# A change to a kernel

A Trainium2 kernel in Tile for eight cores. Each change is traced through the code before it is run; then its result is given, and at the end why.

## The reference

~~~python
import jax, jax.numpy as jnp
from jax import lax
import numpy as np
D_MODEL = 2048
BATCH = 1
SEQ = 256
DEPTH = 1
CHUNK = 64
N_META = 16
D_MIX = D_MODEL
D_POOL = D_MIX // 2
POOL_WINDOWS = (2, 4, 8, 16)
N_POOL_GROUPS = len(POOL_WINDOWS)
POOL_GROUP = D_POOL // N_POOL_GROUPS
D_ATT = D_MIX - D_POOL
HEAD_DIM = 128
N_HEADS = D_ATT // HEAD_DIM
D_IN = D_POOL + 3 * D_ATT + N_HEADS
D_FF = ((8 * D_MODEL // 3 + 255) // 256) * 256
Q_BLOCK = 128
EPS = 1e-6
kernel_name = "hymba_pool_fox_macaron_block"
def rmsnorm(x, g):
    xf = x.astype(jnp.float32)
    y = xf * lax.rsqrt(jnp.mean(xf * xf, axis=-1, keepdims=True) + EPS)
    return (y * g.astype(jnp.float32)).astype(x.dtype)
def swiglu(x, w_gate, w_up, w_down):
    return (jax.nn.silu(x @ w_gate) * (x @ w_up)) @ w_down
def pool_mixer(p, pool_w, pool_scale):
    B, L, _ = p.shape
    pg = p.reshape(B, L, N_POOL_GROUPS, POOL_GROUP)
    c = jnp.cumsum(pg.astype(jnp.float32), axis=1)
    c = jnp.pad(c, ((0, 0), (1, 0), (0, 0), (0, 0)))
    win = jnp.array(POOL_WINDOWS, dtype=jnp.int32)
    end = jnp.arange(1, L + 1, dtype=jnp.int32)[:, None]
    start = jnp.maximum(end - win[None, :], 0)
    gidx = jnp.arange(N_POOL_GROUPS, dtype=jnp.int32)[None, :]
    window_sum = c[:, end, gidx] - c[:, start, gidx]
    count = (end - start).astype(jnp.float32)[None, :, :, None]
    pooled = (window_sum / count - pg.astype(jnp.float32)).astype(p.dtype)
    mixed = jnp.einsum('blgc,gcd->blgd', pooled, pool_w)
    return mixed.reshape(B, L, D_POOL) * pool_scale
def fox_attention(q, k, v, log_f):
    B, L, H, Dh = q.shape
    scale = 1.0 / np.sqrt(Dh).astype(np.float32)
    cum = jnp.cumsum(log_f, axis=-1)
    n_blocks = -(-L // Q_BLOCK)
    Lp = n_blocks * Q_BLOCK
    qp = jnp.pad(q, ((0, 0), (0, Lp - L), (0, 0), (0, 0)))
    cqp = jnp.pad(cum, ((0, 0), (0, 0), (0, Lp - L)))
    qb = qp.reshape(B, n_blocks, Q_BLOCK, H, Dh).transpose(1, 0, 2, 3, 4)
    cqb = cqp.reshape(B, H, n_blocks, Q_BLOCK).transpose(2, 0, 1, 3)
    kpos = jnp.arange(L, dtype=jnp.int32)
    def one_block(args):
        qi, cqi, bi = args
        qpos = bi * Q_BLOCK + jnp.arange(Q_BLOCK, dtype=jnp.int32)
        s = jnp.einsum('bqhd,bkhd->bhqk', qi, k).astype(jnp.float32) * scale
        s = s + (cqi[:, :, :, None] - cum[:, :, None, :])
        s = jnp.where(qpos[:, None] >= kpos[None, :], s, -jnp.inf)
        pr = jax.nn.softmax(s, axis=-1)
        return jnp.einsum('bhqk,bkhd->bqhd', pr.astype(v.dtype), v)
    out = lax.map(one_block, (qb, cqb, jnp.arange(n_blocks, dtype=jnp.int32)))
    out = out.transpose(1, 0, 2, 3, 4).reshape(B, Lp, H * Dh)
    return out[:, :L]
def setup_float32(seed: int = 0) -> dict:
    key = jax.random.key(0)
    ks = jax.random.split(key, 20)
    f32 = jnp.float32
    def nrm(k, shape, s):
        return jax.random.normal(k, shape, f32) * s
    def gain(k, shape):
        return 1.0 + 0.05 * jax.random.normal(k, shape, f32)
    return {
        "x": jax.random.normal(ks[0], (BATCH, SEQ, D_MODEL), f32),
        "meta_tokens": nrm(ks[1], (N_META, D_MODEL), 1.0),
        "ffn1_norm": gain(ks[2], (DEPTH, D_MODEL)),
        "ffn1_w_gate": nrm(ks[3], (DEPTH, D_MODEL, D_FF), D_MODEL ** -0.5),
        "ffn1_w_up": nrm(ks[4], (DEPTH, D_MODEL, D_FF), D_MODEL ** -0.5),
        "ffn1_w_down": nrm(ks[5], (DEPTH, D_FF, D_MODEL), D_FF ** -0.5),
        "mix_norm": gain(ks[6], (DEPTH, D_MODEL)),
        "w_in": nrm(ks[7], (DEPTH, D_MODEL, D_IN), D_MODEL ** -0.5),
        "b_forget": jax.random.uniform(ks[8], (DEPTH, N_HEADS), f32, minval=1.0, maxval=5.0),
        "q_norm": gain(ks[9], (DEPTH, HEAD_DIM)),
        "k_norm": gain(ks[10], (DEPTH, HEAD_DIM)),
        "pool_w": nrm(ks[11], (DEPTH, N_POOL_GROUPS, POOL_GROUP, POOL_GROUP), POOL_GROUP ** -0.5),
        "pool_scale": 1.0 + 0.1 * jax.random.normal(ks[12], (DEPTH, D_POOL), f32),
        "w_out": nrm(ks[13], (DEPTH, D_MIX, D_MODEL), D_MIX ** -0.5),
        "ffn2_norm": gain(ks[14], (DEPTH, D_MODEL)),
        "ffn2_w_gate": nrm(ks[15], (DEPTH, D_MODEL, D_FF), D_MODEL ** -0.5),
        "ffn2_w_up": nrm(ks[16], (DEPTH, D_MODEL, D_FF), D_MODEL ** -0.5),
        "ffn2_w_down": nrm(ks[17], (DEPTH, D_FF, D_MODEL), D_FF ** -0.5),
    }
def reference_float32(x, meta_tokens, ffn1_norm, ffn1_w_gate, ffn1_w_up, ffn1_w_down, mix_norm, w_in,
              b_forget, q_norm, k_norm, pool_w, pool_scale, w_out, ffn2_norm, ffn2_w_gate,
              ffn2_w_up, ffn2_w_down):
    B = x.shape[0]
    meta = jnp.broadcast_to(meta_tokens[None].astype(x.dtype), (B, N_META, D_MODEL))
    h = jnp.concatenate([meta, x], axis=1)
    L = h.shape[1]
    for i in range(DEPTH):
        h = h + 0.5 * swiglu(rmsnorm(h, ffn1_norm[i]), ffn1_w_gate[i], ffn1_w_up[i], ffn1_w_down[i])
        u = rmsnorm(h, mix_norm[i])
        z = u @ w_in[i]
        o = D_POOL
        p = z[..., :o]
        q = z[..., o:o + D_ATT].reshape(B, L, N_HEADS, HEAD_DIM)
        k = z[..., o + D_ATT:o + 2 * D_ATT].reshape(B, L, N_HEADS, HEAD_DIM)
        v = z[..., o + 2 * D_ATT:o + 3 * D_ATT].reshape(B, L, N_HEADS, HEAD_DIM)
        f_logit = z[..., o + 3 * D_ATT:]
        pool_out = pool_mixer(p, pool_w[i], pool_scale[i])
        q = rmsnorm(q, q_norm[i])
        k = rmsnorm(k, k_norm[i])
        log_f = jax.nn.log_sigmoid(f_logit.astype(jnp.float32) + b_forget[i].astype(jnp.float32))
        att_out = fox_attention(q, k, v, log_f.transpose(0, 2, 1))
        mix = jnp.concatenate([pool_out, att_out.astype(pool_out.dtype)], axis=-1)
        h = h + mix @ w_out[i]
        h = h + 0.5 * swiglu(rmsnorm(h, ffn2_norm[i]), ffn2_w_gate[i], ffn2_w_up[i], ffn2_w_down[i])
    return h[:, N_META:]
_drawn_inputs = setup_float32
def setup_float32(seed=0):
    import zlib
    import numpy as np
    out = dict(_drawn_inputs(seed))
    spreads = {}
    factors = {'q_norm': 6.121, 'k_norm': 6.045, 'ffn2_norm': 3.357}
    for name, (base, spread) in spreads.items():
        noise = np.random.default_rng([zlib.crc32(name.encode()), seed]).standard_normal(out[name].shape)
        drawn = base * np.exp(spread * noise) if base else spread * noise
        out[name] = __import__('jax').numpy.asarray(drawn.astype(out[name].dtype))
    for name, factor in factors.items():
        out[name] = (out[name] * factor).astype(out[name].dtype)
    return out
def setup_inputs():
    return {k: jnp.asarray(v).astype(jnp.bfloat16) for k, v in setup_float32(0).items()}
def reference(**inputs):
    out = reference_float32(**{k: v.astype(jnp.float32) for k, v in inputs.items()})
    return jax.tree.map(lambda v: v.astype(jnp.bfloat16), out)
~~~

## The kernel

This version passes the check below. Parts that the changes do not touch are left out, as marked.

~~~python
import ml_dtypes
import numpy as np
import concourse.bass as bass
import concourse.tile as tile
from concourse import masks, mybir
BF = mybir.dt.bfloat16
F32 = mybir.dt.float32
AF = mybir.ActivationFunctionType
OP = mybir.AluOpType
ET = mybir.EngineType
CORES = ("core_a", "core_b", "hbm")
GROUPS = [list(range(8))]
D = 2048
T = 272
NM = 16
S = 256
FF = 704
EPS = 1e-6
BIG = 1e30
KT = 16
HO = (0, 144)
HW = (144, 128)
LN_EXP = "natural_log_exp_and_others"
SILU = "silu_and_others"
def input_shard_spec():
    return {
# ... lines 27 to 32 left out
        "w_out": (None, None, CORES),
    }
def _tables():
    bf = ml_dtypes.bfloat16
    q = np.arange(128)[:, None]
    k = np.arange(T)[None, :]
    mask = np.zeros((128, 144 + T), np.float32)
# ... lines 40 to 46 stand in the diff
            t = j + NM
            full[core, t - w + 1 : t + 1, j] += 1.0 / w
            full[core, t, j] -= 1.0
# ... lines 50 to 55 stand in the diff
    band[:, 0:16, 2] = full[:, 128:144, 128:256]
    band[:, :, 3] = full[:, 144:272, 128:256]
    return mask.astype(bf), band.astype(bf), sel
def kernel(tc, ins, outs):
    nc = tc.nc
    with tc.manual_schedule(engines={ET.PE, ET.Activation, ET.DVE, ET.SP}):
        _body(tc, nc, ins, outs[0])
def _body(tc, nc, ins, out):
    pe, dve, act, pool, sp = nc.tensor, nc.vector, nc.scalar, nc.gpsimd, nc.sync
    pid = sp.partition_id()
    mask, band, sel = _tables()
    d_mask = nc.inline_tensor(mask, name="mask_tab")
    d_band = nc.inline_tensor(band, name="band_tab")
    d_sel = nc.inline_tensor(sel, name="sel_tab")
    SYNC = mybir.DependencyInfo(mybir.DependencyClass.Sync, mybir.DependencyReason.DATA)
    last = []
    def wload(o, i, after=None, depth=3, q=None):
        x = (q or sp).dma_start(out=o, in_=i)
        if depth and len(last) >= depth:
            tc.add_manual_dep(x.ins, last[-depth].ins.name, SYNC, reason="pace")
        if after is not None:
            tc.add_manual_dep(x.ins, after.ins.name, SYNC, reason="turn")
        last.append(x)
    def sload(o, i):
        sp.dma_start(out=o, in_=i)
    with (
        tc.sbuf_pool(name="sb", bufs=1) as sb,
        tc.sbuf_pool(name="wk", bufs=2) as wk,
        tc.psum_pool(name="ps", bufs=6) as ps,
        tc.psum_pool(name="pt", bufs=2) as pt,
    ):
        xrow = sb.tile([128, 2, D], BF, name="xrow", tag="late")
        xmeta = sb.tile([16, D], BF, name="xmeta", tag="lateh")
        nrm = sb.tile([16, 128], BF, name="nrm")
        xv = ins["x"][0].rearrange("(b p) d -> p b d", p=128)
        def load_x(c, q=None):
            cs = slice(c * 512, c * 512 + 512)
            wload(xrow[:, :, cs], xv[:, :, cs], depth=0, q=q)
        load_x(0, act)
# ... lines 95 to 102 stand in the diff
        ones = sb.tile([128, 128], BF, name="ones")
        dve.memset(ones[:], 1.0)
        onesf = sb.tile([128, 128], F32, name="onesf")
# ... lines 106 to 112 stand in the diff
        sq1 = sb.tile([128, 9], BF, name="sq1")
        dve.memset(sq1[:], 0.0)
        dve.memset(sq1[:, 8:9], 1.0)
        gu = {}
        def gu_tiles(n):
            gu[n] = [sb.tile([128, 4, 2 * FF], BF, name=f"{n}_gu{c}", tag=f"wgu{c}") for c in range(4)]
            g = ins[n + "_w_gate"][0].rearrange("(k p) f -> p k f", p=128)
            u = ins[n + "_w_up"][0].rearrange("(k p) f -> p k f", p=128)
            return g, u
        g1_, u1_ = gu_tiles("ffn1")
        def load_gu(n, gv, uv, c, grp, depth):
            t = gu[n][c]
            kd = slice(c * 4, c * 4 + 4)
            if grp == 0:
                wload(t[:, :, 320:FF], gv[:, kd, 320:FF], depth=depth)
                wload(t[:, :, FF + 320 :], uv[:, kd, 320:FF], depth=depth)
            else:
                wload(t[:, :, FF : FF + 320], uv[:, kd, 0:320], depth=depth)
                wload(t[:, :, 0:320], gv[:, kd, 0:320], depth=depth)
# ... lines 132 to 155 left out
        wd1h = sb.tile([64, D], BF, name="wd1h", tag="wd1h")
        wd1v = ins["ffn1_w_down"][0]
        wload(wd1h[:], wd1v[640:704])
        for j in (3, 4, 0, 1, 2):
            wload(wd1[:, j], wd1v[j * 128 : j * 128 + 128])
# ... lines 161 to 165 left out
        def load_dn(n, tiles):
            w = ins[n + "_w_down"][0].rearrange("(r f) c -> f r c", r=8)
            for j in range(5):
                wload(tiles[0][:, j], w[j * 128 : j * 128 + 128])
# ... lines 170 to 176 stand in the diff
        bandt = sb.tile([128, 4, 128], BF, name="bandt")
        sload(bandt[:], d_band[bass.ds(pid, 1), :, :, :].rearrange("o p b t -> p (o b) t"))
# ... lines 179 to 185 stand in the diff
        pe.transpose(p0[:], nrm[:], ident[0:16, 0:16])
        dve.tensor_copy(gT[:], p0[:])
        xT = sb.tile([128, KT, T], BF, name="xT", tag="xT")
        p0 = pt.tile([128, KT, 16], BF, name="pmeta", tag="t")
        for k in range(KT):
            pe.transpose(p0[:, k, :], xmeta[:, k * 128 : k * 128 + 128], ident[0:16, 0:16])
# ... lines 192 to 197 stand in the diff
                pe.transpose(p[:, 128:256], xrow[:, 1, ks], ident)
                warmup(fill)
                if k % 2 == 0:
                    dve.tensor_scalar(xT[:, k, 16:], p[:], gT[:, k : k + 1], None, op0=OP.mult)
                else:
                    act.activation(xT[:, k, 16:], p[:], AF.Copy, scale=gT[:, k : k + 1])
# ... lines 204 to 208 left out
        accA = []
        def mm_chunk(c, ks=range(4)):
            for k in (c * 4 + i for i in ks):
# ... lines 212 to 239 stand in the diff
            dg = wk.tile([128, 128], F32, name="dg", tag=("z", "rr", "sc")[idx], bufs=1)
            dve.tensor_scalar(dg[0:n_, 0:n_], ident[0:n_, 0:n_], ssq[0:n_, idx : idx + 1], None, op0=OP.mult)
            pe.matmul(prb[:, col : col + n_], onesf[0:n_, :], dg[0:n_, 0:n_], start=True, stop=True)
        dve.tensor_copy(rb1[:], prb[:])
        mm_chunk(3, range(1, 4))
        lo, hi = slice(0, 64), slice(64, 128)
        def proj(n, col, rhs, W, ks=range(KT), p=None):
            if p is None:
                p = ps.tile([128, W], F32, name="pgu", tag="acc")
            for k in ks:
                pe.matmul(p[:], gu[n][k // 4][:, k % 4, col : col + 128], rhs(k), start=k == ks_first, stop=k == ks_last)
            return p
        ks_first, ks_last = 0, KT - 1
        def sw(cc, dst, src, sem):
# ... lines 254 to 260 stand in the diff
            o = side * 4352 + (m * 1152 if h == 0 else 2304 + m * 1024)
            return hidr[:, o : o + 8 * HW[h]].rearrange("p (r t) -> p r t", r=8)
        hgA = sb.tile([128, 2, 8, 144], BF, name="hgA")
        hgB = sb.tile([128, 2, 8, 128], BF, name="hgB")
        hgh = (hgA, hgB)
        stA = sb.tile([72, 144], F32, name="stA")
        stB = sb.tile([72, 128], F32, name="stB")
        sth = (stA, stB)
        class Glu:
            def __init__(self, cc, rb, W, off, sems, nm):
                self.cc, self.rb, self.W, self.off, self.sems, self.nm = cc, rb, W, off, sems, nm
# ... lines 272 to 281 left out
            def up(self, i, p):
                dve.tensor_tensor(self._u(i)[hi], p[lo], self.rb[lo], op=OP.mult)
                dve.tensor_tensor(self._u(i + 1)[lo], p[hi], self.rb[hi], op=OP.mult)
            def mixed(self, p):
                self.g[5] = wk.tile([128, self.W], BF, name=f"gh{self.nm}", tag="gh", bufs=2)
                dve.tensor_tensor(self.g[5][lo], p[lo], self.rb[lo], op=OP.mult)
                dve.tensor_tensor(self._u(0)[lo], p[hi], self.rb[hi], op=OP.mult)
            def make(self, i, o):
                n_ = 128 if i < 5 else 64
                s1 = wk.tile([128, self.W], BF, name="s1", tag="s1")
                act.activation(s1[0:n_], self.g[i][0:n_], AF.Silu)
                dve.tensor_tensor(o[0:n_], s1[0:n_], self.u[i][0:n_], op=OP.mult)
            def send(self, i):
                n_ = 128 if i < 5 else 64
                hm = wk.tile([128, self.W], BF, name="hm", tag="hm", bufs=3)
                self.make(i, hm)
# ... lines 298 to 304 stand in the diff
        gc = sb.tile([128, 16], F32, name="gc")
        gqk = sb.tile([128, 1], F32, name="gqk")
        bcol = sb.tile([128, 1], F32, name="bcol")
        wi = sb.tile([128, 4, KT, 128], BF, name="wi", tag="late")
        wid = ins["w_in"][0].rearrange("(k p) f -> p k f", p=128)
        hm1 = sb.tile([128, 6, T], BF, name="hm1")
        with tc.collective(replica_groups=GROUPS, shared_outs=[hidr[:], hidh[:], hgA[:], hgB[:], stA[:], stB[:]], sems=12) as cc:
            sems = cc.sems
            x1 = lambda k: xT[:, k, :]
            G = Glu(cc, rb1, T, 0, None, "1")
# ... lines 315 to 323 left out
            G.up(0, proj("ffn1", ucol(0), x1, T))
            G.gate(0, proj("ffn1", gcol(0), x1, T))
            G.make(0, hm1[:, 0, :])
            for m in range(2):
                ms = slice(m * 128, m * 128 + 128)
                p = pt.tile([128, T], BF, name="ptx", tag="t")
                pe.transpose(p[:, 0:16], xslm[:, ms], ident[0:16, 0:16])
                pe.transpose(p[:, 16:144], xsl[:, 0, ms], ident)
                pe.transpose(p[:, 144:272], xsl[:, 1, ms], ident)
                act.copy(h0T[:, m, :], p[:])
            G.up(1, proj("ffn1", ucol(1), x1, T))
            G.gate(1, proj("ffn1", gcol(1), x1, T))
            G.make(1, hm1[:, 1, :])
# ... lines 337 to 342 stand in the diff
                    wload(wi[:, c, k8], wid[:, k8, bass.ds(pid * 128 + col, 128)])
# ... lines 344 to 354 stand in the diff
                banks = [ps.tile([128, nb, W], F32, name=f"pd{h}{m}", tag="acc") for _ in range(0, 8, nb)]
                snd = xchg(0, h, m)
                full = (3, 4, 0, 1, 2)
                def one(d, j):
                    o = banks[d // nb][:, d % nb, :]
                    col = slice(d * 256 + m * 128, d * 256 + m * 128 + 128)
                    final = d % nb == nb - 1 or d == 7
                    if j < 5:
                        pe.matmul(o, wd1[:, j, col], hm1[:, j, cs], start=False, stop=final and j == full[-1])
                    else:
                        pe.matmul(o, wd1h[:, col], hm1[0:64, 5, cs], start=d % nb == 0, stop=False)
                def evac(b):
                    lo_, hi_ = b * nb, min(8, b * nb + nb)
                    src = banks[b][:, 0 : hi_ - lo_, :]
                    if b == 1:
                        act.copy(snd[:, lo_:hi_], src)
                    else:
                        dve.tensor_copy(snd[:, lo_:hi_], src)
                for d in range(8):
                    one(d, 5)
                if (h, m) == (0, 0):
                    for part in (full[0:4], full[4:]):
                        for d in range(8):
                            for j in part:
                                one(d, j)
                    for b in range(len(banks)):
                        evac(b)
                else:
                    for b in range(len(banks)):
                        for d in range(b * nb, min(8, b * nb + nb)):
# ... lines 385 to 390 stand in the diff
                cc.wait_inc(sem, inc, acquire=[dst])
            def sum1(h, m):
                p = pt.tile([128, HW[h]], F32, name="psum1", tag="t")
                rcv = xchg(1, h, m)
                for r in range(8):
                    pe.matmul(p[:], ident, rcv[:, r, :], start=r == 0, stop=r == 7)
# ... lines 397 to 406 stand in the diff
                for m in range(2):
                    pe.matmul(p[:], wf[:, m, :], hgs[:, m, cs], start=m == 0, stop=False)
                for m in range(2):
                    pe.matmul(p[:], sq1[:], sqs[:, m, cs], start=False, stop=m == 1)
                sts = wk.tile([9, HW[h]], F32, name="sts", tag="sts")
                act.copy(sts[:], p[:])
                inc = cc.remote_dma_broadcast_einops(sth[h][:], sts[:], remote_sem=sems[8 + 3 * h], repeat="R p f -> S (R p) f")
                cc.wait_inc(sems[8 + 3 * h], inc, acquire=[sth[h][:]])
                return cc.last_trigger
            down1(0, 0)
            down1(0, 1)
# ... lines 418 to 435 stand in the diff
            cum = sb.tile([128, T], F32, name="cum")
            vp = sb.tile([128, 3, 2, 128], BF, name="vp")
            ex = sb.tile([128, 64, 128], BF, name="ex", tag="wd1")
# ... lines 439 to 454 stand in the diff
                rb = sb.tile([128, W], F32, name=f"rb2{h}")
                act.activation(rb[:], p[:, 0, :], AF.Ln, scale=1.0 / D, bias=epst[:, 0:1])
                act.activation(rb[:], rb[:], AF.Exp, scale=-0.5)
                rb2[h] = rb
                fl = wk.tile([128, W], F32, name="fl", tag="fl", bufs=1)
                dve.tensor_tensor(fl[:], p[:, 1, :], rb[:], op=OP.mult)
                return fl
            def forget(h, fl):
                W = HW[h]
                cs = slice(HO[h], HO[h] + W)
                fa = wk.tile([128, W], F32, name="fa", tag="fa", bufs=1)
                act.activation(fa[:], fl[:], AF.Abs, bias=bcol[:, 0:1])
                act.activation(fa[:], fa[:], AF.Exp, scale=-1.0)
# ... lines 468 to 473 stand in the diff
                nk = 144 if h == 0 else T
                mk = maskt[:, 0:144] if h == 0 else maskt[:, 144:]
                bias = sb.tile([128, nk], F32, name=f"bias{h}")
# ... lines 477 to 500 stand in the diff
                t = wk.tile([128, 2, W], BF, name="vpT", tag="vpT")
                dve.tensor_tensor(t[:], zz[h, 1][:], rb2[h][:].unsqueeze(1).to_broadcast([128, 2, W]), op=OP.mult)
                return t
            def vp2(h, t):
                p = pt.tile([128, 4, 128], BF, name="pvt", tag="t")
                for c in range(2):
                    pe.transpose(p[:, c, :], t[:, c, 0:128], ident)
                    if h == 0:
                        pe.transpose(p[0:16, 2 + c, :], t[:, c, 128:144], ident)
                act.copy(vp[:, 2 * h], p[:, 0:2])
                if h == 0:
                    act.copy(vp[0:16, 1], p[0:16, 2:4])
            def pooled(h):
                p = pt.tile([128, 128], F32, name="ppool", tag="t")
                if h == 0:
                    pe.matmul(p[:], vp[:, 0, 1, :], bandt[:, 0], start=True, stop=False)
                    pe.matmul(p[:], vp[0:16, 1, 1, :], bandt[0:16, 1], start=False, stop=True)
                else:
                    pe.matmul(p[:], vp[0:16, 1, 1, :], bandt[0:16, 2], start=True, stop=False)
                    pe.matmul(p[:], vp[:, 2, 1, :], bandt[:, 3], start=False, stop=True)
                po = wk.tile([128, 128], BF, name="pooled", tag="pooled")
                act.copy(po[:], p[:])
                sw(cc2, mixr[:, h, 0], po[:], s2[h])
# ... lines 524 to 537 left out
            def probT(h, pb_):
                p = pt.tile([128, 3, 128], BF, name="ppt", tag="t")
                t = wk.tile([128, 3, 128], BF, name="prT", tag="prT")
                pe.transpose(p[:, 0, :], pb_[:, 0:128], ident)
                if h == 1:
                    pe.transpose(p[:, 1, :], pb_[:, 144:272], ident)
                pe.transpose(p[0:16, 2, :], pb_[:, 128:144], ident)
                dve.tensor_copy(t[:, 0 : 1 + h], p[:, 0 : 1 + h])
                act.copy(t[0:16, 2], p[0:16, 2])
                return t
            def attend(h, t):
                p = pt.tile([128, 128], F32, name="po", tag="t")
                pe.matmul(p[:], vp[:, 0, 0, :], t[:, 0], start=True, stop=False)
                if h == 1:
                    pe.matmul(p[:], vp[:, 2, 0, :], t[:, 1], start=False, stop=False)
                pe.matmul(p[:], vp[0:16, 1, 0, :], t[0:16, 2], start=False, stop=True)
# ... lines 554 to 618 stand in the diff
                for m in range(2):
                    pe.matmul(p[:], ones[:, 0:1], sq2[:, m, cs], start=m == 0, stop=m == 1)
                sts = wk.tile([1, 128], F32, name="sts2", tag="sts2")
                act.copy(sts[:], p[:])
                inc = cc2.remote_dma_broadcast_einops(st2[:, h], sts[:], remote_sem=s2[6 + 3 * h], repeat="R p f -> S (R p) f")
                cc2.wait_inc(s2[6 + 3 * h], inc, acquire=[st2[:, h]])
            def rstd3(h):
                rb = sb.tile([128, 128], F32, name=f"rb3{h}")
                p = pt.tile([128, 128], F32, name="prs2", tag="t")
                pe.matmul(p[:], onesf[0:8, :], st2[:, h], start=True, stop=True)
# ... lines 629 to 640 stand in the diff
            load_dn("ffn2", wd2)
            wout(0, 0, 1)
# ... lines 643 to 653 stand in the diff
            fin2(1, 1)
            stat2(1)
        fin = sb.tile([128, 2, 8, 256], BF, name="fin", tag="xT")
        with tc.collective(replica_groups=GROUPS, shared_outs=[hidr[:], hidh[:], fin[:]], sems=14) as cc3:
            s3 = cc3.sems
            rstd3(0)
            identf = sb.tile([128, 128], F32, name="identf")
            dve.tensor_copy(identf[:], ident)
            h2n = sb.tile([128, 2, 256], F32, name="h2n")
            def resid(h):
                p = pt.tile([128, 256], F32, name="ph2", tag="t")
                for m in range(2):
                    pe.transpose(p[:, m * 128 : m * 128 + 128], h2T[:, m, h * 128 : h * 128 + 128], identf[:])
# ... lines 667 to 670 left out
            for h in range(2):
                xs = lambda k: h2g[:, h, k % 2, k // 2, :]
                cols = (("u", 2), ("g", 3), ("u", 3), ("g", 4), ("u", 4))
                acc = [ps.tile([128, 128], F32, name="pgu", tag="acc") for _ in cols]
# ... lines 675 to 711 left out
~~~

## The check

Each version is built for the chip and then run in the instruction-level simulator with its race detector on. The run must end, and the outputs must be finite and agree with the reference within bounds. A version can fail by a data race, a semaphore race, a deadlock, NaN or inf, wrong values, a read of memory that it has not written, or a refusal by the build. The simulator fills memory that was never written with NaN and refuses most reads of bytes that still belong to an earlier tile. Tile gives a tile its slot at its first write; tiles of one tag take their slots in the order in which the code first writes them, while other ready work may be reordered; a deadlock over slots is found when the kernel is built.

## Change 1, to the kernel above

~~~diff
--- before.py
+++ after.py
@@ -40,7 +40,7 @@
     mask[:, 0:144] = np.where(k <= NM + q, 0.0, BIG)[:, 0:144]
     mask[:, 144:] = np.where(k <= 144 + q, 0.0, BIG)
     full = np.zeros((8, T, S), np.float32)
-    sel = np.zeros((8, 72, 256), np.float32)
+    sel = np.zeros((8, 72, 384), np.float32)
     for core in range(8):
         w = (2, 4, 8, 16)[core // 2]
         for j in range(S):
@@ -50,6 +50,7 @@
         for r in range(8):
             sel[core, r * 9 + 8, 0:128] = 1.0
             sel[core, r * 9 + core, 128:256] = 1.0
+            sel[core, r * 9 + 8, 256:384] = 128.0 * EPS / D
     band = np.zeros((8, 128, 4, 128), np.float32)
     band[:, :, 0] = full[:, 0:128, 0:128]
     band[:, 0:16, 1] = full[:, 128:144, 0:128]
@@ -95,8 +96,9 @@
         wload(xmeta[:], ins["meta_tokens"][:, :], depth=0, q=act)
         wload(nrm[:], ins["ffn1_norm"][0].rearrange("(k p) -> k p", p=128), depth=0, q=act)
         act.preload_act_table_set(LN_EXP)
-        warm = sb.tile([128, 512], BF, name="warm", tag="warm")
-        dve.memset(warm[:], 0.0)
+        hidr = sb.tile([128, 40 * S], BF, name="hidr")
+        warm = hidr[:, 0:512]
+        dve.memset(warm, 0.0)
         ident = sb.tile([128, 128], BF, name="ident")
         masks.make_identity(nc, ident[:])
         ident = ident[:]
@@ -106,7 +108,9 @@
         dve.memset(onesf[:], 1.0)
         epst = sb.tile([128, 1], F32, name="epst")
         dve.memset(epst[:], EPS)
-        ssq = sb.tile([128, 6], F32, name="ssq")
+        eps2 = sb.tile([128, 1], F32, name="eps2")
+        dve.memset(eps2[:], EPS * EPS)
+        ssq = sb.tile([128, 11], F32, name="ssq")
         dve.memset(ssq[:], 0.0)
         wf = sb.tile([128, 2, 9], BF, name="wf")
         dve.memset(wf[:], 0.0)
@@ -170,7 +174,7 @@
             wload(tiles[1][:], w[640:704])
         bfr = sb.tile([1, 1], BF, name="bfr")
         sload(bfr[:], ins["b_forget"][:, bass.ds(pid, 1)])
-        selt = sb.tile([72, 256], F32, name="selt")
+        selt = sb.tile([72, 384], F32, name="selt")
         sload(selt[:], d_sel[bass.ds(pid, 1), :, :].rearrange("o p t -> p (o t)"))
         maskt = sb.tile([128, 144 + T], BF, name="maskt")
         sload(maskt[:], d_mask[:, :])
@@ -179,7 +183,7 @@
         def warmup(n):
             for _ in range(n):
                 p = ps.tile([128, 512], F32, name="pwarm", tag="acc")
-                pe.matmul(p[:], warm[:, 0:128], warm[:], start=True, stop=True)
+                pe.matmul(p[:], warm[:, 0:128], warm, start=True, stop=True)
         warmup(6)
         gT = sb.tile([128, 16], F32, name="gT")
         p0 = pt.tile([128, 16], BF, name="p0", tag="t")
@@ -192,6 +196,9 @@
         dve.tensor_tensor(xT[:, :, 0:16], p0[:], gT[:].unsqueeze(2).to_broadcast([128, KT, 16]), op=OP.mult)
         def trans_chunk(c, fill=0):
             for k in range(c * 4, c * 4 + 4):
+                trans(k, fill)
+        def trans(k, fill=0):
+            if True:
                 ks = slice(k * 128, k * 128 + 128)
                 p = pt.tile([128, S], BF, name="ptx", tag="t")
                 pe.transpose(p[:, 0:128], xrow[:, 0, ks], ident)
@@ -212,28 +219,27 @@
                 for i, col in enumerate(colA):
                     pe.matmul(accA[i][:], gu["ffn1"][c][:, k - c * 4, col : col + 128], xT[:, k, :], start=k == 0, stop=k == KT - 1)
         junk = sb.tile([128, D], BF, name="junk", tag="wo")
-        def xsq(half):
-            cs = slice(half * 1024, half * 1024 + 1024)
-            for b in range(2):
-                act.activation(junk[:, cs], xrow[:, b, cs], AF.Square, accum_out=ssq[:, 2 * b + half + 1 : 2 * b + half + 2])
+        def xsq(b, q):
+            cs = slice(q * 512, q * 512 + 512)
+            i = 3 + b * 4 + q
+            act.activation(junk[:, cs], xrow[:, b, cs], AF.Square, accum_out=ssq[:, i : i + 1])
         trans_chunk(0, 1)
         trans_chunk(1, 1)
         accA += [ps.tile([128, T], F32, name=f"accA{i}", tag="acc") for i in range(5)]
         junk2 = sb.tile([16, D], BF, name="junk2", tag="pw")
-        dve.scalar_tensor_tensor(junk2[:], xmeta[:], 1.0, xmeta[:], op0=OP.mult, op1=OP.mult, accum_out=ssq[0:16, 0:1])
-        xsq(0)
-        mm_chunk(0)
-        trans_chunk(2)
-        trans_chunk(3)
-        mm_chunk(1)
-        xsq(1)
-        dve.tensor_tensor(ssq[:, 1:2], ssq[:, 1:2], ssq[:, 2:3], op=OP.add)
-        dve.tensor_tensor(ssq[:, 2:3], ssq[:, 3:4], ssq[:, 4:5], op=OP.add)
+        for k in range(8):
+            mm_chunk(k // 4, (k % 4,))
+            trans(k + 8)
+            if k % 2:
+                xsq(0, k // 2)
+                xsq(1, k // 2)
+            if k == 1:
+                dve.scalar_tensor_tensor(junk2[:], xmeta[:], 1.0, xmeta[:], op0=OP.mult, op1=OP.mult, accum_out=ssq[0:16, 0:1])
+        dve.tensor_reduce(ssq[:, 1:3], ssq[:, 3:11].rearrange("p (b q) -> p b q", q=4), axis=mybir.AxisListType.X, op=OP.add)
         mm_chunk(2)
         act.activation(ssq[:, 0:3], ssq[:, 0:3], AF.Ln, scale=1.0 / D, bias=epst[:, 0:1])
         act.activation(ssq[:, 0:3], ssq[:, 0:3], AF.Exp, scale=-0.5)
         act.preload_act_table_set(SILU)
-        mm_chunk(3, range(0, 1))
         rb1 = sb.tile([128, T], F32, name="rb1")
         prb = pt.tile([128, T], F32, name="prb", tag="t")
         for col, n_, idx in ((0, 16, 0), (16, 128, 1), (144, 128, 2)):
@@ -254,7 +260,6 @@
             inc = cc.remote_dma_broadcast_einops(dst, src, remote_sem=sem, repeat="R p f -> S p R f")
             cc.wait_inc(sem, inc, acquire=[dst])
             return cc.last_trigger
-        hidr = sb.tile([128, 40 * S], BF, name="hidr")
         hid = hidr[:].rearrange("p (j r t) -> p j r t", j=5, r=8)
         hidh = sb.tile([64, 8, S], BF, name="hidh")
         def xchg(side, h, m):
@@ -298,7 +303,8 @@
                 cs = slice(self.off, self.off + self.W)
                 dst = hid[:, i, :, cs] if i < 5 else hidh[:, :, cs]
                 self.trig = sw(self.cc, dst, hm[0:n_], self.sems[i])
-        h0T = sb.tile([128, 2, T], F32, name="h0T")
+        h0T = sb.tile([128, 2, T], BF, name="h0T")
+        hgain = sb.tile([128, 2, T], F32, name="hgain")
         h1T = sb.tile([128, 2, T], F32, name="h1T")
         hgs = sb.tile([128, 2, T], BF, name="hgs")
         sqs = sb.tile([128, 2, T], BF, name="sqs")
@@ -337,6 +343,12 @@
             G.gate(2, proj("ffn1", gcol(2), x1, T))
             G.make(2, hm1[:, 2, :])
             act.preload_act_table_set(LN_EXP)
+            pw = sb.tile([128, 4, 2, 256], BF, name="pw", tag="pw")
+            wload(pw[:], ins["pool_w"][0].rearrange("g (m p) c -> p g m c", p=128))
+            wo = sb.tile([128, KT, 256], BF, name="wo", tag="wo")
+            wov = ins["w_out"][0].rearrange("(k p) c -> p k c", p=128)
+            for c in range(2):
+                wload(wo[:, c * 8 : c * 8 + 8], wov[:, c * 8 : c * 8 + 8])
             for c, col in enumerate((1024, 2048, 3072, 0)):
                 for kk in range(2):
                     k8 = slice(kk * 8, kk * 8 + 8)
@@ -344,11 +356,15 @@
             p = pt.tile([128, 16], BF, name="pgc", tag="t")
             pe.transpose(p[:], rows[:], ident[0:16, 0:16])
             dve.tensor_copy(gc[:], p[:])
+            ghalf = sb.tile([128, 2], F32, name="ghalf")
+            dve.tensor_scalar(ghalf[:], gc[:, 0:2], 0.5, None, op0=OP.mult)
+            for m in range(2):
+                dve.tensor_scalar(hgain[:, m, :], h0T[:, m, :], gc[:, m : m + 1], None, op0=OP.mult)
             dve.scalar_tensor_tensor(gqk[:], gc[:, 4:5], -float(1.0 / np.sqrt(np.float32(128.0))), gc[:, 5:6], op0=OP.mult, op1=OP.mult)
             p = pt.tile([128, 1], F32, name="pb", tag="t")
             pe.matmul(p[:], ones[0:1, :], bfr[0:1, 0:1], start=True, stop=True)
             dve.tensor_copy(bcol[:], p[:])
-            def down1(h, m):
+            def down1(h, m, mid=None):
                 W = HW[h]
                 cs = slice(HO[h], HO[h] + W)
                 nb = 3 if h == 0 else 4
@@ -385,6 +401,8 @@
                             for j in full:
                                 one(d, j)
                         evac(b)
+                        if b == 0 and mid is not None:
+                            mid()
                 sem = sems[2 * h + m]
                 dst = xchg(1, h, m)
                 inc = cc.remote_dma_broadcast_einops(dst, snd, remote_sem=sem, rearrange="R p S w -> S p R w")
@@ -397,10 +415,11 @@
                 return fin1(h, m, p)
             def fin1(h, m, p):
                 cs = slice(HO[h], HO[h] + HW[h])
+                dve.scalar_tensor_tensor(hgs[:, m, cs], p[:], ghalf[:, m : m + 1], hgain[:, m, cs], op0=OP.mult, op1=OP.add)
+                sw(cc, hgh[h][:, m], hgs[:, m, cs], sems[6 + 3 * h + m])
                 dve.scalar_tensor_tensor(h1T[:, m, cs], p[:], 0.5, h0T[:, m, cs], op0=OP.mult, op1=OP.add)
-                dve.tensor_scalar(hgs[:, m, cs], h1T[:, m, cs], gc[:, m : m + 1], None, op0=OP.mult)
                 act.activation(sqs[:, m, cs], h1T[:, m, cs], AF.Square)
-                return sw(cc, hgh[h][:, m], hgs[:, m, cs], sems[6 + 3 * h + m])
+                dve.tensor_scalar(hgain[:, m, cs], h1T[:, m, cs], gc[:, 2 + m : 3 + m], None, op0=OP.mult)
             def stat1(h):
                 cs = slice(HO[h], HO[h] + HW[h])
                 p = pt.tile([9, HW[h]], F32, name="pst", tag="t")
@@ -418,18 +437,20 @@
             sum1(0, 0)
             down1(1, 0)
             sum1(0, 1)
-            tA = stat1(0)
-            down1(1, 1)
-            sum1(1, 0)
-            pw = sb.tile([128, 4, 2, 256], BF, name="pw", tag="pw")
-            wload(pw[:], ins["pool_w"][0].rearrange("g (m p) c -> p g m c", p=128))
-            wo = sb.tile([128, KT, 256], BF, name="wo", tag="wo")
-            wov = ins["w_out"][0].rearrange("(k p) c -> p k c", p=128)
-            for c in range(2):
-                wload(wo[:, c * 8 : c * 8 + 8], wov[:, c * 8 : c * 8 + 8])
+            down1(1, 1, lambda: stat1(0))
             g2_, u2_ = gu_tiles("ffn2")
-            def load_gu2(c, grp):
-                load_gu("ffn2", g2_, u2_, c, grp, 3)
+            def load_gu2(grp, depth):
+                for c in range(4):
+                    t = gu["ffn2"][c]
+                    for h in range(2):
+                        k2 = slice(h * 2, h * 2 + 2)
+                        kd = slice(c * 4 + h * 2, c * 4 + h * 2 + 2)
+                        if grp == 0:
+                            wload(t[:, k2, 320:FF], g2_[:, kd, 320:FF], depth=depth)
+                            wload(t[:, k2, FF + 320 :], u2_[:, kd, 320:FF], depth=depth)
+                        else:
+                            wload(t[:, k2, FF : FF + 320], u2_[:, kd, 0:320], depth=depth)
+                            wload(t[:, k2, 0:320], g2_[:, kd, 0:320], depth=depth)
             zz = {}
             rb2 = {}
             kn = sb.tile([128, T], F32, name="kn")
@@ -439,16 +460,20 @@
             mixr = ex[:, 0:32].rearrange("p (h c r) f -> p h c r f", h=2, c=2)
             h2g = ex[:, 32:64].rearrange("p (h m r) f -> p h m r f", h=2, m=2)
             st2 = sb.tile([8, 2, 128], F32, name="st2")
-            def win(h, c, ks=range(KT)):
-                if c % 2 == 0 and ks[0] == 0:
-                    zz[h, c // 2] = ps.tile([128, 2, HW[h]], F32, name=f"pz{h}{c}", tag="acc")
-                p = zz[h, c // 2]
-                for i in ks:
-                    m, r = i // 8, i % 8
-                    pe.matmul(p[:, c % 2, :], wi[:, c, 2 * r + m, :], hgh[h][:, m, r, :], start=i == 0, stop=i == KT - 1)
+            def win(h, m, cs):
+                if not zz:
+                    pass
+                for c in cs:
+                    if (h, c // 2) not in zz:
+                        zz[h, c // 2] = ps.tile([128, 2, HW[h]], F32, name=f"pz{h}{c}", tag="acc")
+                    p = zz[h, c // 2]
+                    for r in range(8):
+                        pe.matmul(
+                            p[:, c % 2, :], wi[:, c, 2 * r + m, :], hgh[h][:, m, r, :],
+                            start=m == 0 and c % 2 == 0 and r == 0, stop=m == 1 and c % 2 == 1 and r == 7,
+                        )
             def stats(h):
                 W = HW[h]
-                cs = slice(HO[h], HO[h] + W)
                 p = pt.tile([128, 2, W], F32, name="psel", tag="t")
                 pe.matmul(p[:, 0, :], selt[:, 0:128], sth[h][:], start=True, stop=True)
                 pe.matmul(p[:, 1, :], selt[:, 128:256], sth[h][:], start=True, stop=True)
@@ -468,6 +493,10 @@
                 act.activation(fa[:], fa[:], AF.Ln, bias=1.0)
                 mn = wk.tile([128, W], F32, name="mn", tag="mn", bufs=1)
                 dve.tensor_scalar(mn[:], fl[:], bcol[:, 0:1], 0.0, op0=OP.add, op1=OP.min)
+                return mn, fa
+            def forget2(h, mn, fa):
+                W = HW[h]
+                cs = slice(HO[h], HO[h] + W)
                 dve.tensor_tensor(mn[:], mn[:], fa[:], op=OP.subtract)
                 init = 0.0 if h == 0 else cum[:, 143:144]
                 dve.tensor_tensor_scan(cum[:, cs], onesf[:, 0:1].to_broadcast([128, W]), mn[:], init, op0=OP.mult, op1=OP.add)
@@ -477,24 +506,22 @@
                 dve.tensor_tensor(bias[:], cum[:, 0:nk], mk, op=OP.add)
                 return bias
             def norm1(h):
-                W = HW[h]
-                z = wk.tile([128, 2, W], F32, name="z", tag="z", bufs=1)
-                dve.tensor_tensor(z[:], zz[h, 0][:], rb2[h][:].unsqueeze(1).to_broadcast([128, 2, W]), op=OP.mult)
-                zs = wk.tile([128, 2, W], BF, name="zs", tag="zs")
-                act.activation(zs[:], z[:], AF.Square)
-                return z, zs
-            def norm2(h, z, zs):
+                zs = wk.tile([128, 2, HW[h]], BF, name="zs", tag="zs")
+                act.activation(zs[:], zz[h, 0][:], AF.Square)
+                return zs
+            def norm2(h, zs):
                 W = HW[h]
                 p = pt.tile([128, 2, W], F32, name="pn", tag="t")
-                pe.matmul(p[:], ones[:], zs[:], start=True, stop=True)
+                pe.matmul(p[:], selt[:, 256:384], sth[h][:].unsqueeze(1).to_broadcast([72, 2, W]), start=True, stop=False)
+                pe.matmul(p[:], ones[:], zs[:], start=False, stop=True)
                 rr = wk.tile([128, 2, W], F32, name="rr", tag="rr", bufs=1)
-                act.activation(rr[:], p[:], AF.Ln, scale=1.0 / 128, bias=epst[:, 0:1])
+                act.activation(rr[:], p[:], AF.Ln, scale=1.0 / 128, bias=eps2[:, 0:1])
                 act.activation(rr[:], rr[:], AF.Exp, scale=-0.5)
                 cs = slice(HO[h], HO[h] + W)
                 q0 = W - 128
                 qn = sb.tile([128, 128], F32, name=f"qn{h}")
-                dve.scalar_tensor_tensor(qn[:], z[:, 0, q0:], gqk[:, 0:1], rr[:, 0, q0:], op0=OP.mult, op1=OP.mult)
-                dve.tensor_tensor(kn[:, cs], z[:, 1, :], rr[:, 1, :], op=OP.mult)
+                dve.scalar_tensor_tensor(qn[:], zz[h, 0][:, 0, q0:], gqk[:, 0:1], rr[:, 0, q0:], op0=OP.mult, op1=OP.mult)
+                dve.tensor_tensor(kn[:, cs], zz[h, 0][:, 1, :], rr[:, 1, :], op=OP.mult)
                 return qn
             def vp1(h):
                 W = HW[h]
@@ -554,65 +581,77 @@
                 at = wk.tile([128, 128], BF, name="att", tag="att")
                 dve.tensor_copy(at[:], p[:])
                 return sw(cc2, mixr[:, h, 1], at[:], s2[2 + h])
-            win(0, 0)
-            win(0, 1)
+            win(0, 0, range(4))
+            sum1(1, 0)
+            win(0, 1, (0, 1))
             sum1(1, 1)
+            zsA = norm1(0)
+            flA = stats(0)
+            win(0, 1, (2, 3))
             stat1(1)
-            for c in range(4):
-                load_gu2(c, 0)
+            load_gu2(0, 2)
         with tc.collective(replica_groups=GROUPS, shared_outs=[ex[:], st2[:]], sems=10) as cc2:
             s2 = cc2.sems
-            flA = stats(0)
-            zA = norm1(0)
-            win(0, 2)
-            qA = norm2(0, *zA)
-            win(0, 3)
-            biasA = forget(0, flA)
+            mfA = forget(0, flA)
+            qA = norm2(0, zsA)
+            biasA = forget2(0, *mfA)
             tvA = vp1(0)
-            win(1, 0)
+            win(1, 0, range(4))
             prA = score(0, qA, biasA)
             vp2(0, tvA)
-            win(1, 1)
+            win(1, 1, (0, 1))
+            zsB = norm1(1)
+            pooled(0)
             flB = stats(1)
-            zB = norm1(1)
-            pooled(0)
-            win(1, 2)
             tA_ = probT(0, prA)
-            qB = norm2(1, *zB)
-            win(1, 3, range(0, 8))
+            win(1, 1, (2, 3))
+            mfB = forget(1, flB)
             tatA = attend(0, tA_)
-            win(1, 3, range(8, 16))
+            qB = norm2(1, zsB)
+            biasB = forget2(1, *mfB)
+            tvB = vp1(1)
+            load_gu2(1, 2)
             wd2 = dn_tiles("ffn2", "late")
-            for c in range(4):
-                load_gu2(c, 1)
-            biasB = forget(1, flB)
-            tvB = vp1(1)
+            pwT = sb.tile([128, 4, 2, 256], BF, name="pwT", tag="xT")
+            def fold1():
+                for b in range(2):
+                    p = pt.tile([128, 2, 2, 256], BF, name="ppw", tag="t")
+                    for g in range(2):
+                        for dd in range(2):
+                            for m in range(2):
+                                pe.transpose(p[:, g, dd, m * 128 : m * 128 + 128], pw[:, 2 * b + g, m, dd * 128 : dd * 128 + 128], ident)
+                    dve.tensor_tensor(
+                        pwT[:, 2 * b : 2 * b + 2].rearrange("p g d c -> p (g d) c"), p[:].rearrange("p g d c -> p (g d) c"),
+                        gc[:, 8 + 4 * b : 12 + 4 * b].unsqueeze(2).to_broadcast([128, 4, 256]), op=OP.mult,
+                    )
+            def fold2(g):
+                p = ps.tile([128, 2, 256], F32, name="pfold", tag="acc")
+                for m in range(2):
+                    for dd in range(2):
+                        pe.matmul(p[:, m, :], pwT[:, g, dd, m * 128 : m * 128 + 128], wo[:, 2 * g + dd, :], start=dd == 0, stop=dd == 1)
+                if g % 2:
+                    act.copy(wo[:, 2 * g : 2 * g + 2, :], p[:])
+                else:
+                    dve.tensor_copy(wo[:, 2 * g : 2 * g + 2, :], p[:])
             h2T = sb.tile([128, 2, S], F32, name="h2T")
             h2s = sb.tile([128, 2, S], BF, name="h2s")
             sq2 = sb.tile([128, 2, S], BF, name="sq2")
-            mixo = sb.tile([128, 2, 8, 128], BF, name="mixo")
             ph = {}
             rb3 = {}
-            def mixmm(h, g):
-                p = ps.tile([128, 2, 128], F32, name="pmx", tag="acc")
-                for dd in range(2):
-                    for m in range(2):
-                        pe.matmul(p[:, dd, :], pw[:, g, m, dd * 128 : dd * 128 + 128], mixr[:, h, 0, 2 * g + m, :], start=m == 0, stop=m == 1)
-                act.activation(mixo[:, h, 2 * g, :], p[:, 0, :], AF.Copy, scale=gc[:, 8 + 2 * g : 9 + 2 * g])
-                dve.tensor_scalar(mixo[:, h, 2 * g + 1, :], p[:, 1, :], gc[:, 9 + 2 * g : 10 + 2 * g], None, op0=OP.mult)
             def wout(h, m, part):
                 if part == 0:
                     ph[h, m] = ps.tile([128, 128], F32, name=f"ph{h}{m}", tag="acc")
                 p = ph[h, m]
                 for k in range(8):
-                    src = mixo[:, h, k, :] if part == 0 else mixr[:, h, 1, k, :]
+                    src = mixr[:, h, part, k, :]
                     pe.matmul(p[:], wo[:, part * 8 + k, m * 128 : m * 128 + 128], src, start=part == 0 and k == 0, stop=part == 1 and k == 7)
             def fin2(h, m):
                 cs = slice(h * 128, h * 128 + 128)
-                dve.tensor_tensor(h2T[:, m, cs], ph[h, m][:], h1T[:, m, NM + h * 128 : NM + h * 128 + 128], op=OP.add)
-                dve.tensor_scalar(h2s[:, m, cs], h2T[:, m, cs], gc[:, 2 + m : 3 + m], None, op0=OP.mult)
+                c1 = slice(NM + h * 128, NM + h * 128 + 128)
+                dve.scalar_tensor_tensor(h2s[:, m, cs], ph[h, m][:], gc[:, 2 + m : 3 + m], hgain[:, m, c1], op0=OP.mult, op1=OP.add)
+                sw(cc2, h2g[:, h, m], h2s[:, m, cs], s2[4 + 3 * h + m])
+                dve.tensor_tensor(h2T[:, m, cs], ph[h, m][:], h1T[:, m, c1], op=OP.add)
                 act.activation(sq2[:, m, cs], h2T[:, m, cs], AF.Square)
-                sw(cc2, h2g[:, h, m], h2s[:, m, cs], s2[4 + 3 * h + m])
             def stat2(h):
                 cs = slice(h * 128, h * 128 + 128)
                 p = pt.tile([1, 128], F32, name="pst2", tag="t")
@@ -629,12 +668,13 @@
                 act.activation(rb[:], p[:], AF.Ln, scale=1.0 / D, bias=epst[:, 0:1])
                 act.activation(rb[:], rb[:], AF.Exp, scale=-0.5)
                 rb3[h] = rb
+            fold1()
             prB = score(1, qB, biasB)
             vp2(1, tvB)
             for g in range(4):
-                mixmm(0, g)
+                fold2(g)
+            tB_ = probT(1, prB)
             pooled(1)
-            tB_ = probT(1, prB)
             wout(0, 0, 0)
             wout(0, 1, 0)
             tatB = attend(1, tB_)
@@ -643,11 +683,9 @@
             fin2(0, 0)
             wout(0, 1, 1)
             fin2(0, 1)
-            for g in range(4):
-                mixmm(1, g)
-            stat2(0)
             wout(1, 0, 0)
             wout(1, 1, 0)
+            stat2(0)
             wout(1, 0, 1)
             fin2(1, 0)
             wout(1, 1, 1)
~~~

### Trace

1. Hunks in order.
- `sel`/`selt` widen to 384 columns, with a third block `128.0 * EPS / D` on rows `r*9+8`.
- `hidr` is created early and `warm` becomes its first 512 columns. `eps2` is new. `ssq` grows from 6 to 11 columns.
- `trans_chunk` is split into `trans(k)`. `xsq(b, q)` works per quarter row. The order of ffn1 matmul chunks, transposes and squares is rewritten, and `mm_chunk(3, range(0, 1))` is removed.
- `h0T` becomes BF. `hgain` (F32) and `ghalf` are new. The `pw` and `wo` loads move up.
- `down1` gets `mid`. `fin1` builds `hgs` straight from PSUM.
- `load_gu2` issues halves. `win` is ordered by m, with new start/stop flags.
- `forget` is split. `norm1`/`norm2` work on unscaled z.
- `fold1`/`fold2` replace `mixmm`, with `pwT` on tag `xT`. `mixo` and `z` go. `fin2` uses `hgain`.

2. Does `warm = hidr[:, 0:512]` read unwritten bytes? `dve.memset(warm, 0.0)` covers all 512 columns, and `warmup` reads columns 0:128 and 0:512. `hidr` is a shared output of the first collective, entered later; every printed `warmup` call stands before it. The lines left out cannot be judged.

3. `ssq` indices: `i = 3 + b * 4 + q` gives 3..6 for b=0 and 7..10 for b=1. The loop calls `xsq` at k=1,3,5,7 with q=0,1,2,3. The reduce reads 3:11 as `[128,2,4]` and writes columns 1:3. Column 1 serves tokens 16..143 and column 2 tokens 144..271, as `prb` uses them. Column 0 gets the meta sum at k=1. All quarters are covered.

4. Are all transposes made? `trans_chunk(0,1)` and `trans_chunk(1,1)` give k=0..7, and the loop's `trans(k + 8)` gives 8..15. All sixteen slices of `xT` are written.

5. Are all contraction steps accumulated into `accA`? `mm_chunk(k // 4, (k % 4,))` runs:
- k=0: chunk 0, ks (0,), K tile 0, start.
- k=4: chunk 1, ks (0,), tile 4.
- k=7: chunk 1, ks (3,), tile 7.
Then `mm_chunk(2)` with default `range(4)` gives tiles 8..11. Before the change `mm_chunk(3, range(0, 1))` gave tile 12, and `mm_chunk(3, range(1, 4))` after `dve.tensor_copy(rb1[:], prb[:])` gave 13, 14, 15. The diff removes the first. The second lies between hunks: old 212+28=240 maps to new 219+27=246, and the next hunk is 254 to 260, the same offset of 6. It stays `range(1, 4)`. The sequence is therefore 0..11, 13, 14, 15.

6. Could tile 12 enter elsewhere? The generator is `for k in (c * 4 + i for i in ks)`, so only c=3, i=0 yields 12, and no printed call passes it. Start at k=0 and stop at k=15 both still occur, so the group opens and closes normally and every element is written. The five `accA` banks hold finite sums over 15 of 16 tiles. `proj` for the other ffn1 blocks uses the full `range(KT)`.

7. Size of the effect: 128 of 2048 input channels are missing in five of the eleven 128-column blocks of gate/up, a relative error near sqrt(1/16)=0.25 on those pre-activations. That is far above bf16 rounding. It enters `hm1`, then `h1T`, then q and k with gains near 6 each, whose softmax is sharp, and ffn2 with its norm gain of 3.357.

8. `win` flags: for (0, m=0) c=0, r=0 starts and clears the bank's bits; c=1 has no start, finds clear bits and overwrites, as the Trainium skill's PSUM page describes for a shared bank with disjoint columns. c=2 starts the other bank. m=1 adds to both. Stop comes at c odd, r=7, m=1. `norm1(0)` comes after `win(0, 1, (0, 1))`, so bank `zz[0,0]` is complete, while later matmuls write `zz[0,1]`.

9. `norm2` algebra: the first matmul adds 128·EPS·ss/D and the second adds sum z². With scale 1/128 and bias EPS² this is mean(z²)+EPS(ss/D+EPS), which equals the old form divided by rstd². The moving shape is 2×144=288 columns, under 512. DVE operations read one PSUM input, `zz`, and one SBUF input, `rr`.

10. `hgain`: first h0·g1, consumed for `hgs`, then rewritten per h as h1·g2 from `gc[:, 2+m]` after `h1T`. `fin2` reads 16..143 and 144..271, both written. `gc` is copied before `ghalf` and `hgain`.

11. Fold: `ppw` is 2·2·256·2 bytes = 2048, one bank. `pwT[d, g, dd, c]` is scaled by column 8+2g+dd, and b=1 uses 12..15. `fold2` sums over dd and writes row blocks 2g+m, matching the core order in `mixr`. For m=1 the start clears bits, not m=0's finished data. The copy into `wo` follows the matmuls that read the same blocks, through `p`. `pwT` takes the `xT` slot after the last ffn1 use and frees it before `fin`.

12. Slots: tag `acc` has six; four `zz` plus a fold bank fit, and `zz[0,*]` is done by then. `mid` runs `stat1(0)` on a `pt` bank after both halves of `sqs`/`hgs` for h=0 exist. SBUF loses `mixo` (4096 B), `warm` and half of `h0T` against `hgain` 2176 B and 512 B of `selt`: a net shrink. `load_gu2` covers both k halves and both column groups.

13. Weighing: no ordering, space or legality fault appears in the printed lines. The omission of K tile 12 is certain on every schedule, raises no error, and leaves finite numbers. The forecast is wrong values at the output comparison.

Verdict before the run: it gives wrong values (chance of passing: 3 in 100).

### Result

The version gave wrong values.

~~~text
AssertionError: relative error 2.987184e-01 > 2e-2
assert 0.29871835841953737 < 0.02
~~~

## Trying a fix

Steps 5 to 7 found it: the relative error 2.987184e-01 against the bound 2e-2 comes from K tile 12, missing from all five `accA` banks. A repair must feed that tile once before the stop; widening the remaining `mm_chunk(3, range(1, 4))` keeps the new order.

~~~diff
--- before.py
+++ after.py
@@ -248,5 +248,5 @@
             pe.matmul(prb[:, col : col + n_], onesf[0:n_, :], dg[0:n_, 0:n_], start=True, stop=True)
         dve.tensor_copy(rb1[:], prb[:])
-        mm_chunk(3, range(1, 4))
+        mm_chunk(3)
         lo, hi = slice(0, 64), slice(64, 128)
         def proj(n, col, rhs, W, ks=range(KT), p=None):
~~~

The default `range(4)` adds tiles 12 to 15 in order, so each `accA` bank receives all sixteen, with start at 0 and stop at 15 unchanged. No tile, slot or semaphore is added; five matmuls move behind the `prb` group, which uses another bank. The risk is a second fault hidden by the wrong values, in the `hgain` or fold arithmetic or in the lines left out; the printed arithmetic holds, so a pass is likely. Chance of passing: 90 in 100.

The patched version passed the check.

The pass confirms that the missing tile was the whole failure for this check; the patched version was not run on a chip. Widening the call to `mm_chunk(3)` cures the fault and keeps the rest of the change. It gives up the old place of tile 12's matmuls ahead of the `prb` matmuls. A call `mm_chunk(3, range(0, 1))` before `rb1` would also do.

## Why change 1 failed

The rule is from the code: each bank's sum is complete only if every K tile is issued once. Before the change the pair `range(0, 1)` and `range(1, 4)` on chunk 3 protected it. A chip would be harmed too, because the matmul is absent from the program: by the Trainium skill's PSUM page a matmul without start in an open group adds its own output to what the bank holds where the `has_written` bit is set, so no other matmul supplies tile 12.

The trace in hindsight. The forecast was right. Steps 5 and 6 decided it: the calls were listed as K tiles, giving "0..11, 13, 14, 15", and no other printed call gives 12.

Step 7's sqrt(1/16)=0.25 recounts correctly. It estimates the pre-activations and does not derive the error at the output.

The patched version differs from the failing one by one line, so it carries the matters of steps 8 to 12 unchanged: the `win` flags, the scaling in `norm2`, the rewritten `hgain`, the fold and the slots. Its pass settles them together, and for the simulator's check only. Step 2 left the unprinted lines open, and the pass covers those to the same extent.

To carry over. When a change reorders or merges calls that split one matmul accumulation over K, list the K tiles that the remaining calls issue and check that each from 0 to `KT - 1` appears exactly once. Start and stop flags tied to the first and last tile do not reveal a missing middle one.
